# Stick-breaking attention layer: earlier evacuation of the shared values, rebalanced between ScalarE and VectorE, with finer-grained waits in the value and output projections

A Trainium2 kernel in raw Bass, reviewed for correctness before it was run.

## The reference

~~~python
import jax, jax.numpy as jnp
from jax import lax
import numpy as np
D_MODEL = 1024
BATCH = 1
SEQ = 256
DEPTH = 2
CHUNK = 64
Q_BLOCK = 128
N_A_LAYERS = DEPTH // 2
MLA_HEADS = 8
QK_NOPE = 128
QK_ROPE = 64
V_HEAD = 128
Q_LORA = 384
KV_LORA = 256
ROPE_BASE = 10000.0
SB_HEADS = 8
SB_HEAD = 128
D_FF = 2816
N_EXPERTS = 8
TOP_K = 2
D_FF_EXPERT = 2816
EPS = 1e-6
kernel_name = "yoco_mla_stickbreaking_moe_trunk"
def rms_norm(x, g):
    xf = x.astype(jnp.float32)
    y = xf * lax.rsqrt(jnp.mean(xf * xf, axis=-1, keepdims=True) + EPS)
    return (y * g.astype(jnp.float32)).astype(x.dtype)
def rope_cos_sin(positions):
    inv_freq = 1.0 / (ROPE_BASE ** (jnp.arange(0, QK_ROPE, 2, dtype=jnp.float32) / QK_ROPE))
    ang = positions.astype(jnp.float32)[..., None] * inv_freq
    return jnp.cos(ang), jnp.sin(ang)
def apply_rope(x, cos, sin):
    xf = x.astype(jnp.float32)
    x1, x2 = jnp.split(xf, 2, axis=-1)
    return jnp.concatenate([x1 * cos - x2 * sin, x1 * sin + x2 * cos], axis=-1).astype(x.dtype)
def swiglu(h, w_gate_up, w_down):
    g, u = jnp.split(h @ w_gate_up, 2, axis=-1)
    return (jax.nn.silu(g) * u) @ w_down
def mla(h, cos, sin, w_down, q_norm, w_uq, kv_norm, w_ukv, w_o):
    B, S, _ = h.shape
    c_q, c_kv, k_rope = jnp.split(h @ w_down, [Q_LORA, Q_LORA + KV_LORA], axis=-1)
    q = (rms_norm(c_q, q_norm) @ w_uq).reshape(B, S, MLA_HEADS, QK_NOPE + QK_ROPE)
    q_nope = q[..., :QK_NOPE]
    q_rope = apply_rope(q[..., QK_NOPE:], cos[:, :, None, :], sin[:, :, None, :])
    k_rope = apply_rope(k_rope, cos, sin)
    kv = (rms_norm(c_kv, kv_norm) @ w_ukv).reshape(B, S, MLA_HEADS, QK_NOPE + V_HEAD)
    k_nope, v = kv[..., :QK_NOPE], kv[..., QK_NOPE:]
    scale = (QK_NOPE + QK_ROPE) ** -0.5
    outs = []
    for start in range(0, S, Q_BLOCK):
        end = start + Q_BLOCK
        s = (jnp.einsum('bqhd,bkhd->bhqk', q_nope[:, start:end], k_nope[:, :end])
             + jnp.einsum('bqhr,bkr->bhqk', q_rope[:, start:end], k_rope[:, :end]))
        s = s.astype(jnp.float32) * scale
        q_chunk = (start + jnp.arange(Q_BLOCK)) // CHUNK
        k_chunk = jnp.arange(end) // CHUNK
        mask = k_chunk[None, :] <= q_chunk[:, None]
        p = jax.nn.softmax(jnp.where(mask, s, -jnp.inf), axis=-1).astype(v.dtype)
        outs.append(jnp.einsum('bhqk,bkhd->bqhd', p, v[:, :end]))
    o = jnp.concatenate(outs, axis=1).reshape(B, S, MLA_HEADS * V_HEAD)
    return o @ w_o
def stick_breaking(h, w_q, w_o, k, v):
    B, S, _ = h.shape
    q = (h @ w_q).reshape(B, S, SB_HEADS, SB_HEAD)
    scale = SB_HEAD ** -0.5
    outs = []
    for start in range(0, S, Q_BLOCK):
        end = start + Q_BLOCK
        z = jnp.einsum('bqhd,bkhd->bhqk', q[:, start:end], k[:, :end]).astype(jnp.float32) * scale
        t = start + jnp.arange(Q_BLOCK)
        s = jnp.arange(end)
        mask = s[None, :] < t[:, None]
        log_1m_beta = jnp.where(mask, jax.nn.log_sigmoid(-z), 0.0)
        between = lax.cumsum(log_1m_beta, axis=3, reverse=True) - log_1m_beta
        log_a = jnp.where(mask, jax.nn.log_sigmoid(z) + between, -jnp.inf)
        a = jnp.exp(log_a).astype(v.dtype)
        outs.append(jnp.einsum('bhqk,bkhd->bqhd', a, v[:, :end]))
    o = jnp.concatenate(outs, axis=1).reshape(B, S, SB_HEADS * SB_HEAD)
    return o @ w_o
def moe(h, router, w_gate_up, w_down):
    B, S, D = h.shape
    xt = h.reshape(B * S, D)
    probs = jax.nn.softmax((xt @ router).astype(jnp.float32), axis=-1)
    top_p, top_i = lax.top_k(probs, TOP_K)
    top_p = top_p / jnp.sum(top_p, axis=-1, keepdims=True)
    gates = jnp.sum(jax.nn.one_hot(top_i, N_EXPERTS, dtype=jnp.float32) * top_p[..., None], axis=1)
    gates = gates.astype(xt.dtype)
    y = jnp.zeros_like(xt)
    for e in range(N_EXPERTS):
        y = y + gates[:, e:e + 1] * swiglu(xt, w_gate_up[e], w_down[e])
    return y.reshape(B, S, D)
def setup_inputs(seed: int = 0) -> dict:
    key = jax.random.key(seed)
    keys = iter(jax.random.split(key, 64))
    f32 = jnp.float32
    def w(shape, fan_in):
        return jax.random.normal(next(keys), shape, f32) * (fan_in ** -0.5)
    def g(n):
        return 1.0 + 0.01 * jax.random.normal(next(keys), (n,), f32)
    d = {}
    d["x"] = jax.random.normal(next(keys), (BATCH, SEQ, D_MODEL), f32)
    offsets = jax.random.randint(next(keys), (BATCH, 1), 0, 4096, dtype=jnp.int32)
    d["positions"] = offsets + jnp.arange(SEQ, dtype=jnp.int32)[None, :]
    def add_mla(i):
        d[f"attn_norm_{i}"] = g(D_MODEL)
        d[f"mla_w_down_{i}"] = w((D_MODEL, Q_LORA + KV_LORA + QK_ROPE), D_MODEL)
        d[f"mla_q_norm_{i}"] = g(Q_LORA)
        d[f"mla_w_uq_{i}"] = w((Q_LORA, MLA_HEADS * (QK_NOPE + QK_ROPE)), Q_LORA)
        d[f"mla_kv_norm_{i}"] = g(KV_LORA)
        d[f"mla_w_ukv_{i}"] = w((KV_LORA, MLA_HEADS * (QK_NOPE + V_HEAD)), KV_LORA)
        d[f"mla_w_o_{i}"] = w((MLA_HEADS * V_HEAD, D_MODEL), MLA_HEADS * V_HEAD)
    def add_sb(i):
        d[f"attn_norm_{i}"] = g(D_MODEL)
        d[f"sb_w_q_{i}"] = w((D_MODEL, SB_HEADS * SB_HEAD), D_MODEL)
        d[f"sb_w_o_{i}"] = w((SB_HEADS * SB_HEAD, D_MODEL), SB_HEADS * SB_HEAD)
    def add_dense(i):
        d[f"ffn_norm_{i}"] = g(D_MODEL)
        d[f"ffn_w_gate_up_{i}"] = w((D_MODEL, 2 * D_FF), D_MODEL)
        d[f"ffn_w_down_{i}"] = w((D_FF, D_MODEL), D_FF)
    def add_moe(i):
        d[f"ffn_norm_{i}"] = g(D_MODEL)
        d[f"moe_router_{i}"] = w((D_MODEL, N_EXPERTS), D_MODEL)
        d[f"moe_w_gate_up_{i}"] = w((N_EXPERTS, D_MODEL, 2 * D_FF_EXPERT), D_MODEL)
        d[f"moe_w_down_{i}"] = w((N_EXPERTS, D_FF_EXPERT, D_MODEL), D_FF_EXPERT)
    add_mla(0); add_dense(0)
    add_mla(1); add_moe(1)
    d["kv_shared_norm"] = g(D_MODEL)
    d["kv_shared_w"] = w((D_MODEL, 2 * SB_HEADS * SB_HEAD), D_MODEL)
    add_sb(2); add_dense(2)
    add_sb(3); add_moe(3)
    d["final_norm"] = g(D_MODEL)
    return d
def reference(x, positions,
              attn_norm_0, mla_w_down_0, mla_q_norm_0, mla_w_uq_0, mla_kv_norm_0, mla_w_ukv_0, mla_w_o_0,
              ffn_norm_0, ffn_w_gate_up_0, ffn_w_down_0,
              attn_norm_1, mla_w_down_1, mla_q_norm_1, mla_w_uq_1, mla_kv_norm_1, mla_w_ukv_1, mla_w_o_1,
              ffn_norm_1, moe_router_1, moe_w_gate_up_1, moe_w_down_1,
              kv_shared_norm, kv_shared_w,
              attn_norm_2, sb_w_q_2, sb_w_o_2,
              ffn_norm_2, ffn_w_gate_up_2, ffn_w_down_2,
              attn_norm_3, sb_w_q_3, sb_w_o_3,
              ffn_norm_3, moe_router_3, moe_w_gate_up_3, moe_w_down_3,
              final_norm):
    B, S, _ = x.shape
    attn_norms = [attn_norm_0, attn_norm_1, attn_norm_2, attn_norm_3]
    ffn_norms = [ffn_norm_0, ffn_norm_1, ffn_norm_2, ffn_norm_3]
    mla_params = [
        (mla_w_down_0, mla_q_norm_0, mla_w_uq_0, mla_kv_norm_0, mla_w_ukv_0, mla_w_o_0),
        (mla_w_down_1, mla_q_norm_1, mla_w_uq_1, mla_kv_norm_1, mla_w_ukv_1, mla_w_o_1),
    ]
    sb_params = [(sb_w_q_2, sb_w_o_2), (sb_w_q_3, sb_w_o_3)]
    dense_params = [(ffn_w_gate_up_0, ffn_w_down_0), (ffn_w_gate_up_2, ffn_w_down_2)]
    moe_params = [(moe_router_1, moe_w_gate_up_1, moe_w_down_1),
                  (moe_router_3, moe_w_gate_up_3, moe_w_down_3)]
    cos, sin = rope_cos_sin(positions)
    h = x
    k_sh = v_sh = None
    for layer in range(DEPTH):
        if layer < N_A_LAYERS:
            h = h + mla(rms_norm(h, attn_norms[layer]), cos, sin, *mla_params[layer])
        else:
            if layer == N_A_LAYERS:
                kv = (rms_norm(h, kv_shared_norm) @ kv_shared_w).reshape(B, S, 2, SB_HEADS, SB_HEAD)
                k_sh, v_sh = kv[:, :, 0], kv[:, :, 1]
            h = h + stick_breaking(rms_norm(h, attn_norms[layer]), *sb_params[layer - N_A_LAYERS], k_sh, v_sh)
        f_in = rms_norm(h, ffn_norms[layer])
        if layer % 2 == 0:
            h = h + swiglu(f_in, *dense_params[layer // 2])
        else:
            h = h + moe(f_in, *moe_params[layer // 2])
    return rms_norm(h, final_norm)
_drawn_inputs = setup_inputs
def setup_inputs(seed=0):
    import zlib
    import numpy as np
    out = dict(_drawn_inputs(seed))
    spreads = {}
    factors = {'attn_norm_0': 3.372,
     'mla_q_norm_0': 8.0,
     'mla_kv_norm_0': 8.0,
     'ffn_norm_0': 3.881,
     'attn_norm_1': 8.0,
     'ffn_norm_1': 4.006,
     'kv_shared_norm': 7.728,
     'final_norm': 5.741}
    for name, (base, spread) in spreads.items():
        noise = np.random.default_rng([zlib.crc32(name.encode()), seed]).standard_normal(out[name].shape)
        drawn = base * np.exp(spread * noise) if base else spread * noise
        out[name] = __import__('jax').numpy.asarray(drawn.astype(out[name].dtype))
    for name, factor in factors.items():
        out[name] = (out[name] * factor).astype(out[name].dtype)
    return out
~~~

## The kernel before

This version passed the check below.

Parts that the change does not touch are left out, as marked.

~~~python
import numpy as np
from contextlib import ExitStack
import concourse.bass as bass
from concourse import mybir
F32 = mybir.dt.float32
F32R = mybir.dt.float32r
I32 = mybir.dt.int32
ALU = mybir.AluOpType
ACT = mybir.ActivationFunctionType
AX = mybir.AxisListType.X
P = 128
SEQ, D = 256, 1024
TC = SEQ // P
KD = D // P
HEADS = 8
Q_LORA, KV_LORA, ROPE = 384, 256, 64
DOWN = Q_LORA + KV_LORA + ROPE
QH = P + ROPE
CC = (Q_LORA + KV_LORA) // P
FF = 2816
N_EXP = 8
CHUNK = 64
EPS = 1e-6
MLA_SCALE = float(QH) ** -0.5
SB_SCALE = float(P) ** -0.5
NEG = -1e30
RAW = 11
RING = 6
HALF = 1024
GW = 256
NG = FF // GW
FU = 3 * NG
FH = 2 * FU
FC = FF // P
H_DOWN, H_UQ, H_UKV, H_WO = 0, 8, 14, 18
H_FFN = 26
GA = 6
H_FFN_B = H_FFN + 6 * GA
H_SBK = H_FFN + FH
H_SBQ, H_SBV, H_SBO = H_SBK + 8, H_SBK + 16, H_SBK + 24
H_MOE = H_SBK + 32
U_MOE = H_MOE // 2
assert H_MOE % 2 == 0 and FU % RAW == 0 and FH % RING == 0
GU = 22
SMALL = 64
NS = 4
PAIRS = N_EXP - NS
OVF = 6
FIRST_OVF = 2 * PAIRS
ITEMS = FIRST_OVF + OVF
ORDER = (0, 1, 5, 2, 6, 3, 7, 4) + OVF * (-1,)
SUB = 6
# ... lines 53 to 58 left out
SMALL_GROUPS = 4
SMALL_WIDTH = (512, 512, 256, 128)
SMALL_FIRST = (0, 512, 1024, 1280)
SMALL_END = (8, 16, 22, 22)
TR_BANK = 6
HIDDEN_AT = (10, 12, 18, 20, 24, 26)
# ... lines 65 to 96 left out
def build(nc, t, out):
    with ExitStack() as ctx:
        def sb(name, shape, dt=F32):
            return ctx.enter_context(nc.sbuf_tensor(name, shape, dt))
        def sem(name):
            return ctx.enter_context(nc.semaphore(name))
# ... lines 103 to 129 left out
        def over(*specs):
            with ExitStack() as e:
                return [e.enter_context(nc.sbuf_tensor(n, s, d)) for n, s, d in specs]
# ... lines 133 to 174 left out
        ps = ctx.enter_context(nc.psum_tensor("ps", [P, 8, 512], F32))
# ... lines 176 to 186 left out
        dve_step = sem("dve_step")
        act_step = sem("act_step")
        ss_ready = [sem(f"ss_ready{n}") for n in range(5)]
        rstd_ready = [sem(f"rstd_ready{n}") for n in range(5)]
        rb_diag, rb_mm, rb_ready = sem("rb_diag"), sem("rb_mm"), sem("rb_ready")
        xm_ready = sem("xm_ready")
        TRS = 4
        x_tr = [sem(f"x_tr{n}") for n in range(TRS)]
        xhi_ready = [sem(f"xhi_ready{n}") for n in range(TRS)]
        xlo_ready = [sem(f"xlo_ready{n}") for n in range(TRS)]
        g_tr, g_ready = sem("g_tr"), sem("g_ready")
        rc_ready, sin_ready, ident_ready = sem("rc_ready"), sem("sin_ready"), sem("ident_ready")
        c_ss, cfac_ready, cq_ready, ckv_ready, kr_scaled, kr_ready, kr_tr, krT_ready = (
            sem(n) for n in ("c_ss", "cfac_ready", "cq_ready", "ckv_ready", "kr_scaled", "kr_ready", "kr_tr", "krT_ready"))
        c_tr, chi_ready, clo_ready = sem("c_tr"), sem("chi_ready"), sem("clo_ready")
        qn_done, qT_ready, kn_done, kT_ready = sem("qn_done"), sem("qT_ready"), sem("kn_done"), sem("kT_ready")
        krT_zero, suffix_ready = sem("krT_zero"), sem("suffix_ready")
        rot_done = sem("rot_done")
        rot_ready, v_ready, rot_tr, qrT_ready = sem("rot_ready"), [sem(f"v_ready{c}") for c in range(TC)], sem("rot_tr"), sem("qrT_ready")
        s_done, max_done, exp_done, pn_ready = sem("s_done"), sem("max_done"), sem("exp_done"), sem("pn_ready")
        pt_done, probT_ready, o_done, o_hi, o_lo = (sem(n) for n in ("pt_done", "probT_ready", "o_done", "o_hi", "o_lo"))
        skT_ready, sv_ready, sqT_ready = sem("skT_ready"), [sem(f"sv_ready{c}") for c in range(TC)], sem("sqT_ready")
        z_done, ln_done, sp_ready, c_done, a_ready = (
            sem(n) for n in ("z_done", "ln_done", "sp_ready", "c_done", "a_ready"))
        so_done, so_hi, so_lo = sem("so_done"), sem("so_hi"), sem("so_lo")
        silu_done = [sem(f"silu_done{n}") for n in range(3)]
        gated = [sem(f"gated{n}") for n in range(3)]
        gu_tr = [sem(f"gu_tr{n}") for n in range(3)]
        h_hi = [sem(f"h_hi{n}") for n in range(3)]
        h_lo = [sem(f"h_lo{n}") for n in range(3)]
        lg_done, gap_ready, gap_exp = (sem(n) for n in ("lg_done", "gap_ready", "gap_exp"))
        msk_ready, pos_done, items_ready = sem("msk_ready"), sem("pos_done"), sem("items_ready")
        pm_ready, sel_ready, gathered, xe_hi, xe_lo = (sem(n) for n in ("pm_ready", "sel_ready", "gathered", "xe_hi", "xe_lo"))
        sel_tr, selT_ready, y_hi, y_lo, scattered, gt_ready = (sem(n) for n in ("sel_tr", "selT_ready", "y_hi", "y_lo", "scattered", "gt_ready"))
        gbc_in, yg_ready, stored = sem("gbc_in"), sem("yg_ready"), sem("stored")
        y_ready = [sem(f"y_ready{c}") for c in range(TC)]
        order_ready = sem("order_ready")
        small_used, small_silu, small_gated, small_tr, hT_ready, xs_ready, ys_ready = (
            sem(n) for n in ("small_used", "small_silu", "small_gated", "small_tr", "hT_ready", "xs_ready", "ys_ready"))
        even_done, selN_ready = sem("even_done"), sem("selN_ready")
        block = ctx.enter_context(nc.Block())
        def raw_half(hh):
            return raw[:, (hh // 2) % RAW, (hh % 2) * HALF:(hh % 2) * HALF + half_width(hh)]
        def w_hi(hh):
            return whi[:, hh % RING, :]
        def w_lo(hh):
            return wlo[:, hh % RING, :]
        def bank_gu(x, c, par):
            return 2 * par + c
# ... lines 236 to 241 left out
        X_BANKS = [(0, 1, 2, 3), (4, 6, 5, 7), (0, 2, 1, 3), (0, 2, 1, 3)]
        LAST_TR = 5
        FFN = [(GA, 2, H_FFN), (NG - GA, 2, H_FFN_B)]
# ... lines 245 to 256 left out
        def _(sp_eng):
            def load(u, halves):
                if u >= RAW:
                    sp_eng.wait_ge(lo_made, 2 * (u - RAW) + 2)
                for dst, src in halves:
                    sp_eng.dma_start(dst, src).then_inc(landed[u % RAW], 16)
            def rows(u, w, r, width=HALF):
                return [(raw[:, u % RAW, n * HALF:n * HALF + width], w[r + n * P:r + (n + 1) * P, :]) for n in range(2)]
            def square(u0, w):
# ... lines 266 to 288 left out
            def after_big(x, i):
                sp_eng.wait_ge(lo_made, i * FH + 2 * (U_MOE + FU + x - RAW) + 2)
            def after_small(x, p):
                sp_eng.wait_ge(small_used, p * FU + FU + x - RAW + 1)
            def big_loads(i, w, before_it):
                for x in range(FU):
                    if x < RAW:
                        before_it(x)
                    else:
                        sp_eng.wait_ge(lo_made, i * FH + 2 * (U_MOE + x - RAW) + 2)
                    item_unit(x, *w)
            def small_loads(p, w, before_it):
# ... lines 301 to 346 left out
            big_loads(0, (t["moe_w_gate_up_1"][0], t["moe_w_down_1"][0]),
                      lambda x: sp_eng.wait_ge(lo_made, 2 * (U_MOE + x - RAW) + 2))
            sp_eng.wait_ge(items_ready, 2)
            for p in range(PAIRS - 2):
# ... lines 351 to 424 left out
        def _(act):
# ... lines 426 to 533 left out
            def mla_exp(hd):
# ... lines 535 to 537 left out
                for c, (a, b) in enumerate(((0, 128), (128, 384))):
                    nc.scalar.activation(prob[:, hd % 2, a:b], ps[:, hd % 3, a:b], ACT.Exp, bias=nmx[:, hd, c:c + 1],
                                         scale=qscale[:, 0, c:c + 1], accum_out=rs[:, hd, c:c + 1]).then_inc(exp_done, 1)
            mla_exp(0)
            mla_exp(1)
            act.wait_ge(used, H_WO)
            values(1)
            for hd in range(HEADS):
                act.wait_ge(pt_done, hd + 1)
                if hd >= 2:
                    act.wait_ge(o_done, hd - 1)
                copy(probT[:, hd % 2, :], ps[:, 3, 0:384]).then_inc(probT_ready, 1)
                act.wait_ge(o_done, hd + 1)
                copy(xhi[:, hd, :], ps[:, hd % 3, 0:SEQ]).then_inc(o_hi, 1)
                if hd + 2 < HEADS:
                    mla_exp(hd + 2)
# ... lines 554 to 556 left out
            def ffn(x):
                n, nt, base = FFN[x]
                def silu(j):
                    act.wait_ge(used, base + 4 * (j + 1))
                    for c in range(nt):
                        if j >= 2 and c == 0:
                            act.wait_ge(gu_tr[x], j - 1)
                        nc.scalar.activation(gu[:, j % 2, c, :], ps[:, bank_gu(x, c, parity(x, j)), 0:GW], ACT.Silu,
                                             scale=rstd[:, 1, c:c + 1]).then_inc(silu_done[x], 1)
                def high(j):
                    act.wait_ge(gu_tr[x], j + 1)
                    src = ps[:, bank_tr(x, j % 2), 0:2 * nt * P]
                    copy(hhi[:, 2 * j:2 * j + 2, :].rearrange("p a s -> p (a s)"), src).then_inc(h_hi[x], 1)
                for j in range(n):
                    if j >= 1:
# ... lines 572 to 582 left out
            def gathered_high(i, g):
                for b in range(2):
                    act.wait_ge(gathered, g * 2 + b + 1)
                    for k in range(4 * b, 4 * b + 4):
                        copy(xhi[:, k, 0:P], ps[:, 6 + b, (k % 4) * P:(k % 4 + 1) * P],
                             scale=gcol[:, G_FFN1 + k:G_FFN1 + k + 1]).then_inc(xe_hi, 1)
            def gathered_small(g):
                for b in range(2):
                    act.wait_ge(gathered, g * 2 + b + 1)
                    for k in range(4 * b, 4 * b + 4):
                        copy(xs[:, k, :], ps[:, 6 + b, (k % 4) * P:(k % 4) * P + SMALL],
                             scale=gcol[:, G_FFN1 + k:G_FFN1 + k + 1]).then_inc(xs_ready, 1)
            def transposed(g):
                act.wait_ge(sel_tr, g + 1)
                if not isinstance(g, int) or g > 0:
                    act.wait_ge(selT_ready, g)
                copy(selN[:, :], ps[:, TR_BANK, 0:SEQ]).then_inc(selN_ready, 1)
            def big(i, g, following):
                def silu(j):
                    if j % 2 == 0:
                        act.wait_ge(even_done, i * 3 + j // 2 + 1)
                    else:
                        act.wait_ge(used, i * FH + H_MOE + 2 * (8, 16, GU)[j // 2])
                    if j >= 2:
                        act.wait_ge(gu_tr[2], i * SUB + j - 1)
                    w = sub_width(j)
                    nc.scalar.activation(gm[:, j % 2, 0:w], ps[:, sub_bank(j), 0:w], ACT.Silu).then_inc(silu_done[2], 1)
                def high(j):
                    act.wait_ge(gu_tr[2], i * SUB + j + 1)
                    w = sub_width(j)
                    copy(ehi[:, 4 * j:4 * j + w // P, :].rearrange("p a s -> p (a s)"), ps[:, TR_BANK, 0:w]).then_inc(h_hi[2], 1)
                for x in range(2, FU):
                    if x in (7, 15, 21):
# ... lines 616 to 620 left out
                    if x == FU - 1:
                        act.wait_ge(used, i * FH + H_MOE + FH)
                        for m in range(2):
                            copy(xhi[:, 4 * m:4 * m + 4, P:SEQ], ps[:, 4 + m, :].rearrange("p (a s) -> p a s", a=4)).then_inc(y_hi, 1)
                    if x + 3 < FU or following == "big":
                        split_high_unit(H_MOE + RING + 2 * x, i, g)
# ... lines 627 to 635 left out
            def small(p, g, following):
# ... lines 637 to 642 left out
                def hidden(j):
                    act.wait_ge(small_tr, p * SMALL_GROUPS + j + 1)
                    w = SMALL_WIDTH[j]
                    copy(hT[:, SMALL_FIRST[j]:SMALL_FIRST[j] + w], ps[:, TR_BANK, 0:w]).then_inc(hT_ready, 1)
                for j in range(2):
                    silu(j)
# ... lines 649 to 674 left out
            def absolute(g):
                act.wait_ge(z_done, 4 * g + 4)
                step(nc.scalar.activation(four(g)[0], four(g)[1], ACT.Abs))
            def attend(g):
                for hd in range(4 * g, 4 * g + 4):
                    act.wait_ge(c_done, hd + 1)
                    nc.scalar.activation(sp[:, hd, :], ps[:, hd, 0:384], ACT.Exp).then_inc(a_ready, 1)
            def heads_high(g):
                for hd in range(4 * g, 4 * g + 4):
                    act.wait_ge(so_done, hd + 1)
                    copy(xhi[:, hd, :], ps[:, hd, 0:SEQ]).then_inc(so_hi, 1)
            x_high(2)
            squares(2, 0, sp[:, :, :].rearrange("p a s -> p (a s)")[:, 0:D])
            for m in range(8):
                if m == 6:
                    act.wait_ge(rb_mm, 2)
                    copy(rb[:, :], ps[:, 0, 0:SEQ]).then_inc(rb_ready, 1)
                split_high(H_SBK + RING + m)
            for m in range(8):
                split_high(H_SBQ + RING + m)
            for m in range(2):
                split_high(H_SBV + RING + m)
            absolute(0)
            softplus_part(0)
            for m in range(2, 7):
                split_high(H_SBV + RING + m)
            attend(0)
            act.wait_ge(used, H_SBO)
            for n in range(2):
                copy(sv[:, 0, n * 512:(n + 1) * 512], ps[:, 4 + n, :], scale=rstd[:, 2, 0:1]).then_inc(sv_ready[0], 1)
            split_high(H_SBV + RING + 7)
            absolute(1)
            heads_high(0)
            softplus_part(1)
            for m in range(4):
                split_high(H_SBO + RING + m)
            attend(1)
            heads_high(1)
            for m in range(4, 8):
                split_high(H_SBO + RING + m)
            for b in range(3):
                act.wait_ge(x_tr[3], b + 1)
                copy(xr[:, 2 * b:2 * b + 2, :], ps[:, X_BANKS[3][b], :].rearrange("p (a s) -> p a s", a=2)).then_inc(xhi_ready[3], 1)
            squares(3, 0, xm[:, 0, :])
            act.wait_ge(rstd_ready[3], 1)
            act.wait_ge(ss_ready[3], 2)
            copy(xm[:, 1, :], h[:, 1, :], scale=rstd[:, 3, 1:2]).then_inc(xm_ready, 1)
            act.wait_ge(gap_ready, 1)
            nc.scalar.activation(den[:, :], best[:, :], ACT.Exp).then_inc(gap_exp, 1)
            gathered_high(0, 0)
            for x in range(3, 5):
                split_high_unit(H_MOE + 2 * x)
            transposed(0)
            for p in range(PAIRS - 2):
                big(p, 2 * p, "small")
# ... lines 730 to 742 left out
            act.wait_ge(yg_ready, 1)
            copy(yout[:, 0, :], yg[:, 0, :], scale=rstd[:, 4, 0:1]).then_inc(y_ready[0], 1)
        @block.vector
        def _(dve):
            V = nc.vector
            steps = [0]
            def step(ins):
                steps[0] += 1
                ins.then_inc(dve_step, 1)
                dve.wait_ge(dve_step, steps[0])
            def split_low(hh):
                dve.wait_ge(hi_made, hh + 1)
                w, g = half_width(hh), gain_of(hh)
                hi = w_hi(hh)[:, 0:w].bitcast(F32)
                if g is None:
                    V.tensor_tensor(w_lo(hh)[:, 0:w], raw_half(hh), hi, ALU.subtract).then_inc(lo_made, 1)
                else:
                    V.scalar_tensor_tensor(out=w_lo(hh)[:, 0:w], in0=raw_half(hh), scalar=gcol[:, g:g + 1], in1=hi,
                                           op0=ALU.mult, op1=ALU.subtract).then_inc(lo_made, 1)
            def split_low_unit(hh, i=0):
                if gain_of(hh) is not None:
# ... lines 764 to 768 left out
                V.tensor_tensor(wlo[:, s, :].rearrange("p a w -> p (a w)"), raw[:, (hh // 2) % RAW, :],
                                whi[:, s, :].bitcast(F32).rearrange("p a w -> p (a w)"), ALU.subtract).then_inc(lo_made, 2)
            def squares(n, c, junk):
                V.tensor_tensor_reduce(out=junk, in0=h[:, c, :], in1=h[:, c, :], scale=1.0, scalar=0.0,
                                       op0=ALU.mult, op1=ALU.add, accum_out=ss[:, n, c:c + 1]).then_inc(ss_ready[n], 1)
            def row_factors(n, col):
                for c in range(TC):
                    V.tensor_scalar(diag[:, c, :] if n == 0 else sp[:, c, 0:P], ident[:, :], col(c), None, ALU.mult).then_inc(rb_diag, 1)
            def x_low(n, gain=None, banks=range(4)):
                for b in banks:
                    dve.wait_ge(xhi_ready[n], 2 * b + 2)
                    if gain is None:
                        V.tensor_tensor(xlo[:, 2 * b:2 * b + 2, :], ps[:, X_BANKS[n][b], :].rearrange("p (a s) -> p a s", a=2),
                                        xhi[:, 2 * b:2 * b + 2, :].bitcast(F32), ALU.subtract).then_inc(xlo_ready[n], 2)
                        continue
                    for k in (2 * b, 2 * b + 1):
# ... lines 785 to 801 left out
            PI, MAGIC = 3.1415925, 12582912.0
# ... lines 803 to 828 left out
            for hh in range(9, 14):
                split_low(hh)
            dve.wait_ge(used, H_UQ)
            for c in range(TC):
                V.tensor_copy(cn[:, c, Q_LORA:], ps[:, 5 + 2 * c, 0:KV_LORA]).then_inc(ckv_ready, 1)
# ... lines 834 to 921 left out
            def residual(ready, bank):
                for n in range(2):
                    for c in range(TC):
                        hv = h[:, c, n * 512:(n + 1) * 512]
                        V.tensor_tensor(hv, ps[:, bank(c, n), :], hv, ALU.add).then_inc(ready, 1)
            dve.wait_ge(used, H_FFN)
            residual(h_ready[1], lambda c, n: 4 + 2 * c + n)
            def ffn(x):
# ... lines 930 to 988 left out
            def big(i, g, following):
# ... lines 990 to 1000 left out
                for x in range(2, FU):
# ... lines 1002 to 1008 left out
                    if x == FU - 1:
                        for m in range(2):
                            dve.wait_ge(y_hi, i * 2 + m + 1)
                            V.tensor_tensor(xlo[:, 4 * m:4 * m + 4, P:SEQ], ps[:, 4 + m, :].rearrange("p (a s) -> p a s", a=4),
                                            xhi[:, 4 * m:4 * m + 4, P:SEQ].bitcast(F32), ALU.subtract).then_inc(y_lo, 1)
                    if x + 3 < FU or following == "big":
                        split_low_unit(H_MOE + RING + 2 * x, i)
# ... lines 1016 to 1050 left out
            for x in range(2):
                ffn(x)
                dve.wait_ge(used, FFN[x][2] + 6 * FFN[x][0])
                residual(h_ready[2], lambda c, n: bank_out(x, c, n))
            def evacuate(dst, bank0, ready, scale):
                for b in range(4):
                    V.scalar_tensor_tensor(out=dst[:, 2 * b:2 * b + 2, :], in0=ps[:, bank0 + b, :].rearrange("p (a s) -> p a s", a=2),
# ... lines 1058 to 1061 left out
                V.scalar_tensor_tensor(out=sp[:, 4 * g:4 * g + 4, :], in0=ps[:, 4 * g:4 * g + 4, 0:384], scalar=0.0,
                                       in1=sp[:, 4 * g:4 * g + 4, :], op0=ALU.max, op1=ALU.add).then_inc(sp_ready, 1)
            def heads_low(g):
                for hd in range(4 * g, 4 * g + 4):
                    dve.wait_ge(so_hi, hd + 1)
                    V.tensor_tensor(xlo[:, hd, :], ps[:, hd, 0:SEQ], xhi[:, hd, :].bitcast(F32), ALU.subtract).then_inc(so_lo, 1)
            x_low(2)
            split_low(H_SBK + RING - 1)
            squares(2, 1, sp[:, :, :].rearrange("p a s -> p (a s)")[:, D:2 * D])
            for m in range(8):
                if m == 1:
                    dve.wait_ge(rstd_ready[2], 1)
                    row_factors(1, lambda c: rstd[:, 2, c:c + 1])
                split_low(H_SBK + RING + m)
            dve.wait_ge(rb_ready, 2)
            dve.wait_ge(used, H_SBQ)
            evacuate(skT, 4, skT_ready, 1.0)
            for m in range(8):
                split_low(H_SBQ + RING + m)
            dve.wait_ge(used, H_SBV)
            evacuate(sqT, 0, sqT_ready, SB_SCALE)
            for m in range(4):
                split_low(H_SBV + RING + m)
            softplus(0)
            for m in range(4, 7):
                split_low(H_SBV + RING + m)
            dve.wait_ge(used, H_SBO)
            for n in range(2):
                V.tensor_scalar(sv[:, 1, n * 512:(n + 1) * 512], ps[:, 6 + n, :], rstd[:, 2, 1:2], None, ALU.mult).then_inc(sv_ready[1], 1)
            split_low(H_SBV + RING + 7)
            step(V.tensor_tensor(router[:, :, :], router[:, :, :],
                                 gcol[:, G_FFN1:G_FFN1 + KD].unsqueeze(2).to_broadcast([P, KD, N_EXP]), ALU.mult))
            heads_low(0)
            softplus(1)
            for m in range(4):
                split_low(H_SBO + RING + m)
            heads_low(1)
            step(V.tensor_scalar(rank[:, :], iota[:, 0:N_EXP], -1.0, float(N_EXP), ALU.mult, ALU.add))
            for m in range(4, 7):
                split_low(H_SBO + RING + m)
            dve.wait_ge(used, H_MOE)
            residual(h_ready[3], lambda c, n: 2 * c + n)
            dve.wait_ge(x_tr[3], 4)
            V.tensor_copy(xr[:, 6:8, :], ps[:, X_BANKS[3][3], :].rearrange("p (a s) -> p a s", a=2)).then_inc(xlo_ready[3], 1)
            squares(3, 1, xm[:, 1, :])
            dve.wait_ge(rstd_ready[3], 1)
            dve.wait_ge(ss_ready[3], 2)
            V.tensor_scalar(xm[:, 0, :], h[:, 0, :], rstd[:, 3, 0:1], None, ALU.mult).then_inc(xm_ready, 1)
            dve.wait_ge(lg_done, 1)
            step(V.tensor_copy(lg[:, :, :].rearrange("p c e -> p (c e)"), ps[:, 5, 0:TC * N_EXP]))
            def per_token(a):
                return a.unsqueeze(2).to_broadcast([P, TC, N_EXP])
            rank_b = rank[:, :].unsqueeze(1).to_broadcast([P, TC, N_EXP])
            def pick(logits, largest, chosen):
# ... lines 1116 to 1125 left out
            step(V.tensor_tensor(best[:, :], m2[:, :], m1[:, :], ALU.subtract))
            V.tensor_tensor(best[:, :], best[:, :], rstd[:, 3, :], ALU.mult).then_inc(gap_ready, 1)
            dve.wait_ge(pos_done, 1)
            step(V.tensor_copy(posn[:, :, :].rearrange("p c e -> p (c e)"), ps[:, 5, 16:32]))
# ... lines 1130 to 1208 left out
                V.tensor_tensor(yg[:, c, :], h[:, c, :], gbc, ALU.mult).then_inc(yg_ready, 1)
            dve.wait_ge(yg_ready, 2)
            dve.wait_ge(rstd_ready[4], 1)
            V.tensor_scalar(yout[:, 1, :], yg[:, 1, :], rstd[:, 4, 1:2], None, ALU.mult).then_inc(y_ready[1], 1)
        @block.tensor
        def _(pe):
            def mm3(o, a_hi, a_lo, b_hi, b_lo, start, stop):
                pe.matmul(o, a_hi, b_hi, start=start, stop=False, skip_group_check=True)
                pe.matmul(o, a_lo, b_hi, start=False, stop=False, skip_group_check=True)
                return pe.matmul(o, a_hi, b_lo, start=False, stop=stop, skip_group_check=True)
            def mm(o, a, b, start, stop):
                return pe.matmul(o, a, b, start=start, stop=stop, skip_group_check=True)
            def keep_clock(n, bank):
                for _ in range(n):
                    mm(ps[:, bank, 0:P], ident[:, :], ident[:, :], True, True)
            def transpose_x(n, first, second):
                for b in range(4):
                    if b % 2 == 0:
                        pe.wait_ge(*(second if b else first))
                    for k in (2 * b, 2 * b + 1):
                        for c in range(TC):
                            last = pe.transpose(ps[:, X_BANKS[n][b], (k % 2) * SEQ + c * P:(k % 2) * SEQ + (c + 1) * P],
                                                h[:, c, k * P:(k + 1) * P], ident[:, :])
                    last.then_inc(x_tr[n], 1)
            def tokens_out(k, hh, banks, width=512):
                for c in range(TC):
                    for n in range(2):
                        w = slice(n * 512, (n + 1) * 512)
                        last = mm3(ps[:, banks[c][n], :], xhi[:, k, c * P:(c + 1) * P], xlo[:, k, c * P:(c + 1) * P],
                                   w_hi(hh)[:, w], w_lo(hh)[:, w], k == 0, k == KD - 1)
                last.then_inc(used, 1)
            def features_out(k, hh, bank0):
                for hd in range(HEADS):
                    w = slice(hd * P, (hd + 1) * P)
                    last = mm3(ps[:, bank0 + hd // 2, (hd % 2) * SEQ:(hd % 2 + 1) * SEQ], w_hi(hh)[:, w], w_lo(hh)[:, w],
                               xhi[:, k, :], xlo[:, k, :], k == 0 and hd % 2 == 0, k == KD - 1)
                last.then_inc(used, 1)
            pe.wait_ge(ident_ready, 1)
            keep_clock(8, 3)
            pe.wait_ge(gain0_in, 16)
            pe.transpose(ps[:, 7, 0:KD], grow[0:KD, :], ident[0:KD, 0:KD]).then_inc(g_tr, 1)
            transpose_x(0, (x_in[0], 16), (x_in[1], 16))
            keep_clock(11, 5)
            pe.wait_ge(g_ready, 1)
            for k in range(KD):
                pe.wait_ge(xlo_ready[0], k + 1)
                if k == 2:
                    pe.wait_ge(small_in, 16 * 6)
                    pe.transpose(ps[:, 0, 0:G_ALL], grow[0:G_ALL, :], ident[0:G_ALL, 0:G_ALL]).then_inc(g_tr, 1)
                pe.wait_ge(lo_made, H_DOWN + k + 1)
                for c in range(TC):
                    for n, (a, b) in enumerate(((0, Q_LORA), (Q_LORA, DOWN))):
                        last = mm3(ps[:, 4 + 2 * c + n, 0:b - a], xhi[:, k, c * P:(c + 1) * P], xlo[:, k, c * P:(c + 1) * P],
                                   w_hi(H_DOWN + k)[:, a:b], w_lo(H_DOWN + k)[:, a:b], k == 0, k == KD - 1)
                last.then_inc(used, 1)
            keep_clock(7, 3)
            pe.wait_ge(g_ready, 2)
# ... lines 1266 to 1294 left out
            pe.wait_ge(clo_ready, 2)
            pe.wait_ge(lo_made, H_UQ + 3)
            query_rotary(0)
            query_features(0)
            pe.wait_ge(kr_ready, 1)
            pe.transpose(ps[:, 7, 0:P], kr[:, 0, :], ident[:, :]).then_inc(used, 3)
            pe.transpose(ps[:, 7, P:2 * P], kr[:, 1, :], ident[:, :]).then_inc(kr_tr, 1)
            pe.wait_ge(clo_ready, 3)
            pe.wait_ge(lo_made, H_UQ + 6)
            query_rotary(1)
            query_features(1).then_inc(used, 3)
            pe.wait_ge(rb_diag, 2)
            for c in range(TC):
                last = mm(ps[:, 6, c * P:(c + 1) * P], ones[:, :], diag[:, c, :], c == 0, c == TC - 1)
            last.then_inc(rb_mm, 1)
            for hd in range(HEADS):
                if hd % 4 == 0:
                    pe.wait_ge(lo_made, H_UKV + hd // 2 + 2)
                if hd % 2 == 0:
                    pe.wait_ge(qT_ready, hd // 2 + 1)
# ... lines 1315 to 1331 left out
            def value_features(g):
                for c in range(TC):
                    for k in range(2):
                        hh = H_UKV + 2 * g + k
                        v_hi, v_lo = (f(hh).rearrange("p (a r) -> p a r", r=2 * P)[:, :, P:2 * P] for f in (w_hi, w_lo))
                        last = mm3(ps[:, 4 + c + 2 * g, :].rearrange("p (a r) -> p a r", r=P),
                                   chi[:, 3 + k, c * P:(c + 1) * P], clo[:, 3 + k, c * P:(c + 1) * P], v_hi, v_lo,
                                   k == 0, k == 1)
                last.then_inc(used, 2)
            value_features(0)
            def scores(hd):
# ... lines 1343 to 1362 left out
            for hd in range(HEADS):
# ... lines 1364 to 1375 left out
                if hd >= 1:
                    pe.wait_ge(o_lo, hd)
                    pe.wait_ge(lo_made, H_WO + hd)
                    tokens_out(hd - 1, H_WO + hd - 1, ((4, 5), (6, 7)))
            pe.wait_ge(o_lo, HEADS)
            pe.wait_ge(lo_made, H_WO + HEADS)
            tokens_out(HEADS - 1, H_WO + HEADS - 1, ((4, 5), (6, 7)))
            def products(x, j):
# ... lines 1384 to 1386 left out
                for m in range(4):
                    hh = base + 4 * j + m
                    pe.wait_ge(lo_made, hh + 1)
                    if j == 0 and x == 0:
                        pe.wait_ge(xlo_ready[1], 2 * m + 2)
# ... lines 1392 to 1507 left out
            def big(i, g, following, next_i):
# ... lines 1509 to 1520 left out
                for d in range(FU - GU):
                    hh = H_MOE + 2 * (GU + d)
                    pe.wait_ge(lo_made, i * FH + hh + 2)
                    if d % 2 == 0:
                        pe.wait_ge(h_lo[2], i * SUB + d // 2 + 1)
                    for m in range(2):
                        for n in range(2):
                            f = 2 * d + n
                            w = slice(m * 512, (m + 1) * 512)
                            last = mm3(ps[:, 4 + m, :], ehi[:, f, :], elo[:, f, :],
                                       w_hi(hh + n)[:, w], w_lo(hh + n)[:, w], f == 0, f == FC - 1)
                    last.then_inc(used, 2)
                    if GU + d + 1 in HIDDEN_AT:
                        transposes(HIDDEN_AT.index(GU + d + 1))
# ... lines 1535 to 1543 left out
                for c in range(TC):
                    for n in range(2):
                        o = ps[:, 4 + 2 * c + n, :].rearrange("p (a s) -> p a s", a=4)
                        w = selT[:, c * P:(c + 1) * P]
                        mm(o, w, xhi[:, 4 * n:4 * n + 4, P:SEQ], True, False)
                        mm(o, w, xlo[:, 4 * n:4 * n + 4, P:SEQ], False, True).then_inc(scattered, 1)
            def small(p, g, following, next_i):
                def transposes(j):
# ... lines 1552 to 1596 left out
            def logits(g):
                for hd in range(4 * g, 4 * g + 4):
# ... lines 1599 to 1602 left out
                    mm(z[:, SEQ:384], ident_r[:, :], hide_r[:, :], False, True).then_inc(z_done, 1)
            def suffix_sums(g):
                pe.wait_ge(suffix_ready, 1)
                pe.wait_ge(sp_ready, g + 1)
                for hd in range(4 * g, 4 * g + 4):
                    z, s = ps[:, hd, :], sp[:, hd, :]
                    mm(z[:, 0:SEQ], neg_from[:, :], s[:, 0:SEQ], False, False)
                    mm(z[:, SEQ:384], neg_from[:, :], s[:, SEQ:384], False, False)
                    mm(z[:, P:SEQ], neg_ones[:, :], s[:, SEQ:384], False, True).then_inc(c_done, 1)
            def sb_outputs(g):
                for hd in range(4 * g, 4 * g + 4):
                    pe.wait_ge(a_ready, hd + 1)
                    o = ps[:, hd, :]
                    mm(o[:, 0:SEQ], sv[:, 0, hd * P:(hd + 1) * P], sp[:, hd, 0:SEQ], True, False)
                    mm(o[:, P:SEQ], sv[:, 1, hd * P:(hd + 1) * P], sp[:, hd, SEQ:384], False, True).then_inc(so_done, 1)
            transpose_x(2, (h_ready[2], 6), (h_ready[2], 8))
            for k in range(KD):
                pe.wait_ge(xlo_ready[2], k + 1)
                if k == 5:
                    pe.wait_ge(rb_diag, 4)
                    for c in range(TC):
                        last = mm(ps[:, 0, c * P:(c + 1) * P], ones[:, :], sp[:, c, 0:P], c == 0, c == TC - 1)
                    last.then_inc(rb_mm, 1)
                pe.wait_ge(lo_made, H_SBK + k + 1)
                features_out(k, H_SBK + k, 4)
            pe.wait_ge(rb_ready, 2)
            for k in range(KD):
                pe.wait_ge(lo_made, H_SBQ + k + 1)
                features_out(k, H_SBQ + k, 0)
            pe.wait_ge(skT_ready, 4)
            for k in range(KD):
                if k == 2:
                    pe.wait_ge(sqT_ready, 4)
                    logits(0)
                if k == 7:
                    suffix_sums(0)
                pe.wait_ge(lo_made, H_SBV + k + 1)
                tokens_out(k, H_SBV + k, ((4, 5), (6, 7)))
            pe.wait_ge(sv_ready[0], 2)
            pe.wait_ge(sv_ready[1], 2)
            logits(1)
            sb_outputs(0)
            for g in range(2):
                pe.wait_ge(so_lo, 4 * g + 4)
                for k in range(4 * g, 4 * g + 4):
                    pe.wait_ge(lo_made, H_SBO + k + 1)
                    tokens_out(k, H_SBO + k, ((0, 1), (2, 3)))
                if g == 0:
                    suffix_sums(1)
                    sb_outputs(1)
            keep_clock(5, 4)
            transpose_x(3, (h_ready[3], 2), (h_ready[3], 4))
            for k in range(KD):
                if k in (2, 4):
                    keep_clock(1, 4)
                if k < 6:
                    pe.wait_ge(xhi_ready[3], k // 2 + 1)
                else:
                    pe.wait_ge(xlo_ready[3], 1)
                for c in range(TC):
                    last = mm(ps[:, 5, c * N_EXP:(c + 1) * N_EXP], xr[:, k, c * P:(c + 1) * P], router[:, k, :],
                              k == 0 and c == 0, k == KD - 1)
            last.then_inc(lg_done, 1)
            keep_clock(12, 4)
            pe.wait_ge(msk_ready, 1)
            mm(ps[:, 5, 16:24], before[:, :], msk[:, 0, :], False, True)
            mm(ps[:, 5, 24:32], ones[:, :], msk[:, 0, :], False, False)
            mm(ps[:, 5, 24:32], before[:, :], msk[:, 1, :], False, True)
            mm(ps[:, 5, 32:40], ones[:, :], msk[:, 0, :], False, False)
            mm(ps[:, 5, 32:40], ones[:, :], msk[:, 1, :], False, True).then_inc(pos_done, 1)
# ... lines 1673 to 1688 left out
INPUTS = ["x", "positions", "attn_norm_0", "mla_w_down_0", "mla_q_norm_0", "mla_w_uq_0", "mla_kv_norm_0",
# ... lines 1690 to 1692 left out
def kernel(**inputs):
# ... lines 1694 to 1697 left out
    for name in INPUTS:
        a = np.ascontiguousarray(inputs[name])
        arrays[f"{name}_dram"] = a
        t[name] = nc.dram_tensor(f"{name}_dram", a.shape, mybir.dt.from_np(a.dtype), kind="ExternalInput").ap()
    out = nc.dram_tensor("out_dram", (1, SEQ, D), F32, kind="ExternalOutput").ap()
# ... lines 1703 to 1706 left out
~~~

## The change

The change shortens the stall between the shared-value projection and the second group of heads. The last three value steps run token chunk 0 first, so ScalarE can evacuate banks 4 and 5 behind a new semaphore `sv_half` while TensorE finishes chunk 1. The chunk 1 evacuation is then divided between VectorE (bank 6) and ScalarE (bank 7). The output projection waits for each head's low part as it needs it, instead of for a whole group of four.

~~~diff
--- before.py
+++ after.py
@@ -207,9 +207,9 @@
         pt_done, probT_ready, o_done, o_hi, o_lo = (sem(n) for n in ("pt_done", "probT_ready", "o_done", "o_hi", "o_lo"))
         skT_ready, sv_ready, sqT_ready = sem("skT_ready"), [sem(f"sv_ready{c}") for c in range(TC)], sem("sqT_ready")
         z_done, ln_done, sp_ready, c_done, a_ready = (
             sem(n) for n in ("z_done", "ln_done", "sp_ready", "c_done", "a_ready"))
-        so_done, so_hi, so_lo = sem("so_done"), sem("so_hi"), sem("so_lo")
+        so_done, so_hi, so_lo, sv_half = sem("so_done"), sem("so_hi"), sem("so_lo"), sem("sv_half")
         silu_done = [sem(f"silu_done{n}") for n in range(3)]
         gated = [sem(f"gated{n}") for n in range(3)]
         gu_tr = [sem(f"gu_tr{n}") for n in range(3)]
         h_hi = [sem(f"h_hi{n}") for n in range(3)]
@@ -695,15 +695,19 @@
             for m in range(2):
                 split_high(H_SBV + RING + m)
             absolute(0)
             softplus_part(0)
-            for m in range(2, 7):
+            for m in range(2, 5):
                 split_high(H_SBV + RING + m)
+            act.wait_ge(sv_half, 1)
+            for n in range(2):
+                copy(sv[:, 0, n * 512:(n + 1) * 512], ps[:, 4 + n, :], scale=rstd[:, 2, 0:1]).then_inc(sv_ready[0], 1)
+            split_high(H_SBV + RING + 5)
             attend(0)
             act.wait_ge(used, H_SBO)
-            for n in range(2):
-                copy(sv[:, 0, n * 512:(n + 1) * 512], ps[:, 4 + n, :], scale=rstd[:, 2, 0:1]).then_inc(sv_ready[0], 1)
-            split_high(H_SBV + RING + 7)
+            copy(sv[:, 1, 512:1024], ps[:, 7, :], scale=rstd[:, 2, 1:2]).then_inc(sv_ready[1], 1)
+            for m in range(6, 8):
+                split_high(H_SBV + RING + m)
             absolute(1)
             heads_high(0)
             softplus_part(1)
             for m in range(4):
@@ -1082,14 +1086,14 @@
             evacuate(sqT, 0, sqT_ready, SB_SCALE)
             for m in range(4):
                 split_low(H_SBV + RING + m)
             softplus(0)
-            for m in range(4, 7):
+            for m in range(4, 6):
                 split_low(H_SBV + RING + m)
             dve.wait_ge(used, H_SBO)
-            for n in range(2):
-                V.tensor_scalar(sv[:, 1, n * 512:(n + 1) * 512], ps[:, 6 + n, :], rstd[:, 2, 1:2], None, ALU.mult).then_inc(sv_ready[1], 1)
-            split_low(H_SBV + RING + 7)
+            V.tensor_scalar(sv[:, 1, 0:512], ps[:, 6, :], rstd[:, 2, 1:2], None, ALU.mult).then_inc(sv_ready[1], 1)
+            for m in range(6, 8):
+                split_low(H_SBV + RING + m)
             step(V.tensor_tensor(router[:, :, :], router[:, :, :],
                                  gcol[:, G_FFN1:G_FFN1 + KD].unsqueeze(2).to_broadcast([P, KD, N_EXP]), ALU.mult))
             heads_low(0)
             softplus(1)
@@ -1229,14 +1233,17 @@
                         for c in range(TC):
                             last = pe.transpose(ps[:, X_BANKS[n][b], (k % 2) * SEQ + c * P:(k % 2) * SEQ + (c + 1) * P],
                                                 h[:, c, k * P:(k + 1) * P], ident[:, :])
                     last.then_inc(x_tr[n], 1)
-            def tokens_out(k, hh, banks, width=512):
+            def tokens_of(c, k, hh, banks):
+                for n in range(2):
+                    w = slice(n * 512, (n + 1) * 512)
+                    last = mm3(ps[:, banks[c][n], :], xhi[:, k, c * P:(c + 1) * P], xlo[:, k, c * P:(c + 1) * P],
+                               w_hi(hh)[:, w], w_lo(hh)[:, w], k == 0, k == KD - 1)
+                return last
+            def tokens_out(k, hh, banks):
                 for c in range(TC):
-                    for n in range(2):
-                        w = slice(n * 512, (n + 1) * 512)
-                        last = mm3(ps[:, banks[c][n], :], xhi[:, k, c * P:(c + 1) * P], xlo[:, k, c * P:(c + 1) * P],
-                                   w_hi(hh)[:, w], w_lo(hh)[:, w], k == 0, k == KD - 1)
+                    last = tokens_of(c, k, hh, banks)
                 last.then_inc(used, 1)
             def features_out(k, hh, bank0):
                 for hd in range(HEADS):
                     w = slice(hd * P, (hd + 1) * P)
@@ -1629,23 +1636,32 @@
             for k in range(KD):
                 pe.wait_ge(lo_made, H_SBQ + k + 1)
                 features_out(k, H_SBQ + k, 0)
             pe.wait_ge(skT_ready, 4)
-            for k in range(KD):
+            for k in range(5):
                 if k == 2:
                     pe.wait_ge(sqT_ready, 4)
                     logits(0)
-                if k == 7:
-                    suffix_sums(0)
                 pe.wait_ge(lo_made, H_SBV + k + 1)
                 tokens_out(k, H_SBV + k, ((4, 5), (6, 7)))
+            for c in range(TC):
+                for k in range(5, KD):
+                    if c == 0:
+                        pe.wait_ge(lo_made, H_SBV + k + 1)
+                    last = tokens_of(c, k, H_SBV + k, ((4, 5), (6, 7)))
+                    if c == 1:
+                        last.then_inc(used, 1)
+                    if c == 1 and k == 5:
+                        suffix_sums(0)
+                if c == 0:
+                    last.then_inc(sv_half, 1)
             pe.wait_ge(sv_ready[0], 2)
             pe.wait_ge(sv_ready[1], 2)
             logits(1)
             sb_outputs(0)
             for g in range(2):
-                pe.wait_ge(so_lo, 4 * g + 4)
                 for k in range(4 * g, 4 * g + 4):
+                    pe.wait_ge(so_lo, k + 1)
                     pe.wait_ge(lo_made, H_SBO + k + 1)
                     tokens_out(k, H_SBO + k, ((0, 1), (2, 3)))
                 if g == 0:
                     suffix_sums(1)
~~~

## The check

The check is the build for the chip, then a run in the instruction-level simulator with its race detector on. The run must end, and the outputs must be finite and agree with the reference within bounds. The ways it can end:

A. it passes
B. a data race: two accesses to the same memory (SBUF, PSUM or DRAM) that nothing orders, a PSUM bank conflict among them
C. a semaphore race: a wait that different increments can meet, or an increment or clear that is not ordered with a wait and can change what the wait sees
D. deadlock or hang: instructions wait on each other for ever, whether the build finds the cycle, the simulator stops, or the run times out
E. NaN or inf turns up in an output or on the way
F. wrong values: finite, but they differ from the reference by more than the check allows
G. a read of memory that was never written or still holds another tile's data, or an access out of bounds
H. the build refuses the kernel: no space, an operand or instruction that the hardware rules do not allow, or a check of the builder such as low-precision accumulation
I. the chip stops the program with an error

## The review, before the run

**Ring counts.** `used` still rises once per value step: five times in `tokens_out`, then three times from the `c == 1` trips, ending at `H_SBO`. The weight slots of k=5..7 serve both chunks and are released only after chunk 1. `split_high(H_SBV + RING + 5)` needs chunk 1 of k=5, which TensorE issues before `suffix_sums(0)`. The split sequences still cover m=0..7 once each, in order, on both engines. Safe.

**Deadlock around `sv_half`.**
- TensorE reaches the increment after `lo_made >= H_SBV + 8`. Those halves are m=0 and m=1, split before `absolute(0)` and `softplus(0)`.
- `suffix_sums(0)` needs `sp_ready >= 1`. VectorE reaches it after low splits m=2 and m=3, whose high halves ScalarE makes before waiting on `sv_half`.
- `attend(0)` needs `c_done`, which follows. No cycle.

**Banks 4 to 7.** `sv_half` follows chunk 0's last matmul, and from then on TensorE writes banks 6 and 7 and, in `suffix_sums(0)`, banks 0 to 3. ScalarE reading banks 4 and 5 is therefore separate. Bank 6 on VectorE and bank 7 on ScalarE both follow `used >= H_SBO`. `logits(1)` reuses all four banks only after `sv_ready[0] >= 2` and `sv_ready[1] >= 2`.

**`sv_ready[1]`.** Two engines now add one each, the total is 2 and the wait is 2, so no partial sum meets it. `xm_ready` already has the same two-engine form.

**Accumulation flags.** `tokens_of` keeps `k == 0` and `k == KD - 1`, and the chunks occupy different banks. The reordering leaves each bank's sum over k unchanged.

**`sv[:, 0]` written earlier.** The declaration is not shown and could overlay another buffer. The write moves ahead of chunk 1's last three steps and `suffix_sums(0)`, and on ScalarE of `attend(0)` and the splits m=5 and m=6, so the risk is likely small.

**Output projection, the least trusted place.** The old code waited `so_lo, 4 * g + 4` before the first step of a group. The new code waits `pe.wait_ge(so_lo, k + 1)` per step. That covers the `xhi[:, k]` and `xlo[:, k]` operands, but the old wait also protected the destination banks.

- `sb_outputs(0)` leaves heads 0 to 3 in `ps[:, hd, :]`, which is banks 0, 1, 2 and 3.
- `heads_high` on ScalarE reads `ps[:, hd, 0:SEQ]`, and `heads_low` on VectorE reads it again.
- `tokens_out(k, H_SBO + k, ((0, 1), (2, 3)))` writes all four banks on every k. At k=0 it overwrites them with `start=True`.

With `so_lo == 1`, only head 0's reads are known to be finished. TensorE may then write bank 1 in `tokens_of(0, 0, ...)` with n=1, followed by banks 2 and 3. The ScalarE and VectorE reads of heads 1, 2 and 3 have no ordering against those writes.

The other wait does not help. `lo_made >= H_SBO + 1` is met by the split with m=2, and VectorE has completed all splits through m=7 (`lo_made = H_SBO + 6`) before `heads_low(0)` begins.

Bank 0's three matmuls may give the reads a head start in time, so the numbers could even come out right. No semaphore guarantees it. The Trainium skill's PSUM page says TensorE writing a bank while ScalarE or VectorE reads it in the same quadrant raises a collision error, and that PSUM must be guarded by bank.

For g=1 the finer wait is sound: heads 4 to 7 are in banks 4 to 7, while the projection accumulates in banks 0 to 3. The fault is confined to g=0, where the wait must remain `so_lo >= 4` before k=0.

**Numerics and shapes.** The `sv` halves `0:512` and `512:1024` match banks 6 and 7, with the same `rstd[:, 2, 1:2]` factor. Nothing new is read unwritten.

Chances: A 4%, B 89%, C 1%, D 1%, E 0.5%, F 3%, G 0.5%, H 0.5%, I 0.5%.
Forecast: B

## The result

The version failed with a data race.

~~~text
PsumBankConflict: PSUM bank conflict (core 0): PE WRITE(ps) and the earlier Activation READ(ps) both use PSUM bank 1, partitions 0-31, and nothing orders them: the earlier instruction is Activation instruction #226 and engine PE is only synchronized with Activation instructions through #225. Two engines may not access one 2048-byte PSUM bank within the same 32-partition quadrant at the same time, reads included and whether or not their bytes overlap (here partitions 0-127 on Activation and 0-127 on PE): the bank is one single-ported RAM per partition and the hardware does not arbitrate. On trn2 the NEFF runs to completion and NRT reports TRAINIUM_NC_ERROR_TYPE_PSUM_COLLISION (NRT_EXEC_COMPLETED_WITH_ERR, code 1004), a colliding read can return corrupted data and a colliding Activation or DVE write is mostly dropped; measured for every pairing of a PE write, an Activation read or write and a DVE read or write in one block, clean across quadrants and across banks. Order the two with a semaphore wait, or put them on different banks. (neuron-cc's scheduler fences such pairs, in a pass concourse does not run; Tile serializes the accesses to each PSUM bank.)
Prior Instruction I-3807 : ACT Activation wait:S[so_done]>=2 out=[dt.float32r@xhi_set+256:[[2048, 128], [1, 256]]] in=[dt.float32@ps_set+512:[[4096, 128], [1, 256]], 0, 1, 0] func=ActivationFunctionType.Copy  update:S[so_hi]++1
Current Instruction I-8712 :  PE Matmult out=[dt.float32@ps_set+512:[[4096, 128], [1, 512]]] in=[dt.float32r@whi_set+2560:[[6144, 128], [1, 512]], dt.float32r@xhi_set:[[2048, 128], [1, 128]]] start_tensor_calc=True stop_tensor_calc=False tile_size=(128, 128) tile_position=(0, 0) 
~~~

## The repair

A later version passed the same check. Against the failing version:

~~~diff
--- before.py
+++ after.py
@@ -1654,21 +1654,26 @@
                         suffix_sums(0)
                 if c == 0:
                     last.then_inc(sv_half, 1)
             pe.wait_ge(sv_ready[0], 2)
             pe.wait_ge(sv_ready[1], 2)
             logits(1)
             sb_outputs(0)
             for g in range(2):
                 for k in range(4 * g, 4 * g + 4):
-                    pe.wait_ge(so_lo, k + 1)
                     pe.wait_ge(lo_made, H_SBO + k + 1)
-                    tokens_out(k, H_SBO + k, ((0, 1), (2, 3)))
+                    for c in range(TC):
+                        if k == 0:
+                            pe.wait_ge(so_lo, 2 * c + 2)
+                        elif k >= 4:
+                            pe.wait_ge(so_lo, k + 1)
+                        last = tokens_of(c, k, H_SBO + k, ((0, 1), (2, 3)))
+                    last.then_inc(used, 1)
                 if g == 0:
                     suffix_sums(1)
                     sb_outputs(1)
             keep_clock(5, 4)
             transpose_x(3, (h_ready[3], 2), (h_ready[3], 4))
             for k in range(KD):
                 if k in (2, 4):
                     keep_clock(1, 4)
                 if k < 6:
~~~

## Why

**The fault.** In the output projection, the change replaced `pe.wait_ge(so_lo, 4 * g + 4)`, taken once per group, with `pe.wait_ge(so_lo, k + 1)`, taken once per step. The new wait follows the operands: step k reads `xhi[:, k]` and `xlo[:, k]`, which are ready when `so_lo` reaches k + 1. It does not follow the destination. `tokens_out(k, H_SBO + k, ((0, 1), (2, 3)))` writes banks 0, 1, 2 and 3 on every k.

Those banks may still be in use. `sb_outputs(0)` leaves head hd of 0 to 3 in `ps[:, hd, :]`, which is bank hd. `heads_high(0)` reads each on ScalarE with `copy(xhi[:, hd, :], ps[:, hd, 0:SEQ])`, and `heads_low(0)` reads it again on VectorE before raising `so_lo`. At k = 0 TensorE asks `so_lo` for no more than 1, which proves that head 0 has been read twice and says nothing of heads 1 to 3.

**How the message arises.**
- The Activation instruction waits `S[so_done]>=2`, reads `ps_set+512` (bank 1), writes `xhi_set+256` and raises `so_hi`. That is head 1's copy in `heads_high(0)`.
- The matmul writes `ps_set+512` over 512 columns, with `xhi_set` at offset 0 (k = 0, chunk 0) and `whi_set+2560`. H_SBO is 116 and RING is 6, so `H_SBO + 0` lies in ring slot 2, which starts at 2048. Adding 512 gives n = 1. The instruction is the first matmul of `mm3` in `tokens_of(0, 0, ...)` for n = 1, the projection's first one to touch bank 1.
- "only synchronized with Activation instructions through #225" fits a chain that ends at head 0's copy, with head 1's copy as #226.

The remaining wait, `lo_made >= H_SBO + 1`, gives no cover: VectorE reaches it with weight split m = 2 in the `H_SBV` group, before `heads_low(0)`.

**The repair.** It opens `tokens_out` into a loop over chunks. At k = 0 it takes `pe.wait_ge(so_lo, 2 * c + 2)`. Chunk 0 writes banks 0 and 1 and waits for heads 0 and 1. Chunk 1 writes banks 2 and 3 and waits for heads 2 and 3. Each count covers ScalarE as well, because `heads_low` waits `so_hi` for the same head before its own read.

For k = 1 to 3 no wait is needed, because `so_lo` has already reached 4. For k >= 4, `so_lo, k + 1` stays: heads 4 to 7 lie in banks 4 to 7, so there only the operands matter. This is a cure: each overwritten bank is now ordered after both of its readers.

`last.then_inc(used, 1)` only keeps the increment that `tokens_out` made. The `sv_half` order, the split of `sv_ready[1]` and the moved weight splits have nothing to do with the fault; the repair diff leaves them alone, and the later version passed.

**Not settled.** The run names one pair. The same missing order applies to the VectorE reads of head 1 and to banks 2 and 3, but no message shows them. Whether the output values would have been wrong is not shown either.

## On a chip

Yes, this can do harm on a chip: the Trainium skill's PSUM page says a TensorE write and a ScalarE read in one bank and quadrant at once are not arbitrated, raise the collision error (status 1004) and can return wrong data to the reader. Even without a same-cycle collision, a matmul that ran before head 1's copy would overwrite that head's output, as the code shows. How often the timing would bring the two together is not run.

## The review in hindsight

The review was right in letter and cause. The deciding step was to ask what else the removed wait had protected: "That covers the `xhi[:, k]` and `xlo[:, k]` operands, but the old wait also protected the destination banks." It then matched `ps[:, hd, :]` for heads 0 to 3 with `((0, 1), (2, 3))`, and predicted bank 1, written by `tokens_of(0, 0, ...)` with n=1, as the first unsafe write. That is the bank in the message, and the matmul in the message belongs to that step. It also showed with counts that `lo_made` could not stand in for the missing order.

One flaw is real. "the wait must remain `so_lo >= 4` before k=0" asks for more than is needed. Chunk 0 writes only banks 0 and 1, so `so_lo >= 2` is enough there, and 4 is not needed until chunk 1. The repair uses that finer pair and passed. Its statement that the finer wait is sound for g=1 held: the repair keeps that wait and passed.

## What to carry to other kernels

When a wait is loosened to match an instruction's operands, list its destinations too: one wait may have been guarding both the data read and the PSUM banks overwritten. A step that reads one head but writes four banks must be ordered after the earlier readers of every bank it writes. Count this per bank, as the Trainium skill's PSUM page advises, and, if an early start is wanted, split the wait by the banks each part writes while still covering each part's operands.
